# A change to a kernel

A Trainium2 kernel in Tile. Each change is traced through the code before it is run; then its result is given, and at the end why.

## The inputs

From the reference program:

~~~python
D_MODEL = 1024
BATCH = 1
SEQ = 512
DEPTH = 2
N_A_LAYERS = DEPTH // 2
N_B_LAYERS = DEPTH - N_A_LAYERS
HG_EXPAND = 128
HG_HEADS = D_MODEL // HG_EXPAND
HG_DV = D_MODEL // HG_HEADS
HG_CHUNK = 32
ATT_HEAD_DIM = 64
ATT_Q_HEADS = D_MODEL // ATT_HEAD_DIM
ATT_KV_HEADS = 2
ATT_GROUP = ATT_Q_HEADS // ATT_KV_HEADS
WINDOW = 128
D_FF = 2816
CONV_WIDTH = 3
EPS = 1e-6
F32 = jnp.float32
GRID_W = 64
CTX_LEN = 256
N_MIXERS = 4
Q_BLOCK = 128
NORM_EPS = 1e-6
NEG_INF = -1e30
ROPE_BASE = 10000.0
ROPE_DIM = 64
MLA_HEADS = 8
MLA_Q_RANK = 384
MLA_KV_RANK = 256
MLA_NOPE = 128
MLA_ROPE = ROPE_DIM
MLA_V = 128
MLA_WIDTH = MLA_HEADS * MLA_V
HY_WIDTH = D_MODEL
HY_ORDER = 2
HY_SHORT = 3
HY_EMB = 33
HY_BANDS = (HY_EMB - 1) // 2
HY_FILT_HIDDEN = 64
HY_DECAY_TARGET = 1e-2
HY_FAST_DECAY = 0.3
HY_SLOW_DECAY = 1.5
SWA_Q_HEADS = 16
SWA_KV_HEADS = 4
SWA_GROUP = SWA_Q_HEADS // SWA_KV_HEADS
SWA_HEAD_DIM = ROPE_DIM
SWA_WINDOW = 128
SWA_WIDTH = SWA_Q_HEADS * SWA_HEAD_DIM
def setup_inputs(seed=0):
    out = dict(first_inputs(seed))
    for name, value in second_inputs(seed + 1).items():
        if name != "x":
            out[name + "_2"] = value
    return out
def setup_inputs(seed=0):
    import zlib
    import numpy as np
    out = dict(_drawn_inputs(seed))
    spreads = {}
    factors = {'hg_norm': 2.819,
     'hg_lb_logits': 6.912,
     'hg_out_norm': 4.362,
     'kv_norm': 8.0,
     'attn_norm': 8.0,
     'attn_sinks': 2.993,
     'ffn_norm': 3.039,
     'ffn_conv_b': 4.276,
     'final_norm': 2.858,
     'ctx_2': 7.584,
     'c_ctx_2': 3.128,
     'norm_g_2': 8.0,
     'ada_b_2': 7.149,
     'final_g_2': 2.801,
     'mla_q_norm_g_2': 8.0,
     'mla_kv_norm_g_2': 8.0,
     'mla_w_uq_2': 3.449,
     'hy_conv_b_2': 8.0,
     'hy_filt_freq_2': 8.0}
    for name, (base, spread) in spreads.items():
        noise = np.random.default_rng([zlib.crc32(name.encode()), seed]).standard_normal(out[name].shape)
        drawn = base * np.exp(spread * noise) if base else spread * noise
        out[name] = __import__('jax').numpy.asarray(drawn.astype(out[name].dtype))
    for name, factor in factors.items():
        out[name] = (out[name] * factor).astype(out[name].dtype)
    return out
~~~

## The kernel

This version passes the check below. Parts that the changes do not touch are left out, as marked.

~~~python
import math
from contextlib import ExitStack, contextmanager
import numpy as np
import concourse.bacc as bacc
import concourse.bass as bass
import concourse.tile as tile
from concourse import mybir
from concourse.bass_utils import run_bass_kernel_spmd
F32 = mybir.dt.float32
F32R = mybir.dt.float32r
I32 = mybir.dt.int32
U8 = mybir.dt.uint8
AF = mybir.ActivationFunctionType
ALU = mybir.AluOpType
AX = mybir.AxisListType
PSUM = bass.MemoryType.PSUM
P = 128
T = 512
D = 1024
KD = D // P
NT = T // P
EPS = 1e-6
DFF = 2816
NFF = DFF // P
HFF = NFF // 2
WU = 1024
SLOPES = 2.0 ** (-8.0 * np.arange(1, 17) / 16)
class Vecs:
    def __init__(self):
        self.cols = []
        self.at = {}
        self.n = 0
    def add(self, name, v):
        v = np.asarray(v).reshape(-1)
        k = v.size // P
        self.at[name] = (self.n, k)
        self.cols.append(v.reshape(k, P).T)
        self.n += k
def w_feat(w):
    k, n = w.shape
    return np.ascontiguousarray(w.reshape(k // P, P, n // P, P).transpose(2, 1, 0, 3)).reshape(n // P, P, k)
def w_tok(w, cols, kper):
    k, n = w.shape
    a = w.reshape(k // P // kper, kper, P, n // cols, cols).transpose(3, 0, 2, 1, 4)
    return np.ascontiguousarray(a).reshape(n // cols, k // P // kper, P, kper * cols)
def x_feat(x):
    t, d = x.shape
    return np.ascontiguousarray(x.T.reshape(d // P, P, t).transpose(1, 0, 2))
# ... lines 49 to 162 left out
def build(nc, tc, a, vat, out, ctx, stop=None):
    def pool(name, space=None):
        if space is None:
            return ctx.enter_context(tc.tile_pool(name=name, bufs=1))
        return ctx.enter_context(tc.tile_pool(name=name, bufs=1, space=space))
    cp = pool("const")
    sp = pool("sb")
    dp = ctx.enter_context(tc.tile_pool(name="dram", bufs=1, space=bass.MemoryType.DRAM))
    phase = [None, None, None]
    cnt = [0]
    BUFS = dict(xh=8, xl=8, raw=3, whi=3, wlo=3, sq=2, sqt=2)
    def sb(tag, n=512, dt=F32, bufs=None):
        cnt[0] += 1
        if tag in ("t", "rb"):
            return phase[0].tile([P, n], dt, name=f"{tag}_{cnt[0]}", tag=tag, bufs=phase[2][tag])
        return sp.tile([P, n], dt, name=f"{tag}_{cnt[0]}", tag=tag, bufs=bufs or BUFS[tag])
    def pt(tag, n=512, dt=F32, bufs=1):
        cnt[0] += 1
        return phase[0].tile([P, n], dt, name=f"{tag}_{cnt[0]}", tag=tag, bufs=bufs)
    def ppair(bufs):
        return pt("ph", 512, F32R, bufs), pt("pl", 512, F32R, bufs)
    @contextmanager
    def in_phase(name, **banks):
        with tc.tile_pool(name=name, bufs=1, reuse_waits="tile") as p_:
            with tc.tile_pool(name=name + "_ps", bufs=1, space=PSUM, reuse_waits="tile") as q_:
                phase[:] = p_, q_, dict(dict(t=6, rb=1), **banks)
                yield
    fill = [None]
    @contextmanager
    def filler(name):
        with tc.tile_pool(name=name, bufs=1, reuse_waits="tile") as p_:
            fill[0] = p_
            yield
    def fl(tag, n=512, dt=F32, bufs=1):
        cnt[0] += 1
        return fill[0].tile([P, n], dt, name=f"{tag}_{cnt[0]}", tag=tag, bufs=bufs)
    def small(n=4):
        cnt[0] += 1
        return sp.tile([P, n], F32, name=f"sm_{cnt[0]}", tag=f"sm{n}", bufs=8 if n == 8 else 24)
    def ps(tag="acc", n=512):
        cnt[0] += 1
        if isinstance(phase[2][tag], str):
            tag = phase[2][tag]
        return phase[1].tile([P, n], F32, name=f"{tag}_{cnt[0]}", tag=tag, bufs=phase[2][tag])
    def const(name, shape, dt=F32):
        t = cp.tile(shape, dt, name=name)
        nc.sync.dma_start(t, a[name])
        return t
    vec = const("vec", list(a["vec"].shape))
    def vcol(name, k=0):
        o, n = vat[name]
        return vec[:, o + k : o + k + 1]
    def vall(name):
        o, n = vat[name]
        return vec[:, o : o + n]
    h = [cp.tile([P, T], F32, name=f"h{k}") for k in range(KD)]
    ones = cp.tile([P, P], F32, name="ones")
    nc.gpsimd.memset(ones, 1.0)
    def wload(src, n):
        raw = sb("raw", WU)
        nc.sync.dma_start(raw[:, :n], src)
        hi = sb("whi", WU, F32R)
        nc.scalar.copy(hi[:, :n], raw[:, :n])
        lo = sb("wlo", WU, F32R)
        nc.vector.tensor_sub(lo[:, :n], raw[:, :n], hi[:, :n].bitcast(F32))
        return hi, lo
    def mm3(dst, wh, wl, xh, xl, first, last):
        nc.tensor.matmul(dst, wh, xh, start=first, stop=False)
        nc.tensor.matmul(dst, wh, xl, start=False, stop=False)
        nc.tensor.matmul(dst, wl, xh, start=False, stop=last)
    def proj_feat(src, xs):
        ks = len(xs)
        acc = ps()
        parts = -(-ks * P // WU)
        per = -(-ks // parts)
        for k0 in range(0, ks, per):
            k1 = min(ks, k0 + per)
            wh, wl = wload(src[:, k0 * P : k1 * P], (k1 - k0) * P)
            for k in range(k0, k1):
                c = slice((k - k0) * P, (k - k0 + 1) * P)
                mm3(acc, wh[:, c], wl[:, c], xs[k][0], xs[k][1], k == 0, k == ks - 1)
        return acc
    def proj_tok_q(src, xs):
        ws = [wload(src[i], 1024) for i in range(2)]
        for t_ in range(NT):
            s = slice(t_ * P, (t_ + 1) * P)
            acc = ps()
            for k in range(KD):
                wh, wl = ws[k // 4]
                c = slice((k % 4) * 256, (k % 4 + 1) * 256)
                xh, xl = xs[k]
                nc.tensor.matmul(acc[:, :256], xh[:, s], wh[:, c], start=k == 0, stop=False)
                nc.tensor.matmul(acc[:, :256], xl[:, s], wh[:, c], start=False, stop=False)
                nc.tensor.matmul(acc[:, :256], xh[:, s], wl[:, c], start=False, stop=k == KD - 1)
            yield t_, acc[:, :256]
    def proj_tok(src, xs, tags, before=None):
        accs = [ps(tg) for tg in tags]
        for kk in range(KD // 2):
# ... lines 261 to 263 left out
            for j in range(2):
                k = 2 * kk + j
                c = slice(j * 512, (j + 1) * 512)
                for t_ in range(NT):
                    s = slice(t_ * P, (t_ + 1) * P)
                    xh, xl = xs[k]
                    nc.tensor.matmul(accs[t_], xh[:, s], wh[:, c], start=k == 0, stop=False)
                    nc.tensor.matmul(accs[t_], xl[:, s], wh[:, c], start=False, stop=False)
                    nc.tensor.matmul(accs[t_], xh[:, s], wl[:, c], start=False, stop=k == KD - 1)
        return accs
    def split(src, scale=None, dst=None):
        hi, lo = dst or (sb("xh", 512, F32R), sb("xl", 512, F32R))
        if scale is None:
            nc.scalar.copy(hi, src)
            nc.vector.tensor_sub(lo, src, hi.bitcast(F32))
        else:
            nc.scalar.activation(hi, src, AF.Copy, scale=scale)
            nc.vector.scalar_tensor_tensor(lo, src, scale, hi.bitcast(F32), ALU.mult, ALU.subtract)
        return hi, lo
    def rsqrt(dst, x, n):
        y = small(n)
        nc.vector.tensor_scalar(y.bitcast(I32), x.bitcast(I32), 1, None, ALU.logical_shift_right)
        nc.vector.tensor_scalar(y.bitcast(I32), y.bitcast(I32), -1, 0x5F3759DF, ALU.mult, ALU.add)
        for i in range(3):
            u = small(n)
            nc.vector.scalar_tensor_tensor(u, y, -0.5, x, ALU.mult, ALU.mult)
            nc.vector.tensor_mul(u, u, y)
            o = dst if i == 2 else small(n)
            nc.vector.scalar_tensor_tensor(o, u, 1.5, y, ALU.add, ALU.mult)
            y = o
    def sumsq(tiles, scales=None, n=T, tag="sq"):
        acc = sb(tag)[:, :n]
        for k, t_ in enumerate(tiles):
            q = sb("sqt")[:, :n] if k else acc
            nc.scalar.activation(q, t_, AF.Square, scale=1.0 if scales is None else scales[k])
            if k:
                nc.vector.tensor_add(acc, acc, q)
        return acc
    def tok_sums(acc, nt=NT):
        s = ps("aux0")
        for c in range(nt):
            nc.tensor.matmul(s[:, c : c + 1], acc[:, c * P : (c + 1) * P], ones[:, 0:1], start=True, stop=True)
        return s
    def bcast(rt, nt=NT, r=None):
        b = ps("aux0")
        for c in range(nt):
            dg = sb("dg", P, bufs=4)
            nc.vector.tensor_scalar(dg, ident, rt[:, c : c + 1], None, ALU.mult)
            nc.tensor.matmul(b[:, c * P : (c + 1) * P], ones, dg, start=True, stop=True)
        if r is None:
            r = sb("rb")
        nc.vector.tensor_copy(r[:, : nt * P], b[:, : nt * P])
        return r
    def transpose4(dst, srcs):
        for c, src in enumerate(srcs):
            nc.tensor.transpose(dst[:, c * P : (c + 1) * P], src, ident)
    def rms_rt(acc, n=D, nt=NT):
        s = tok_sums(acc, nt)
        v = small(nt)
        nc.vector.tensor_scalar(v, s[:, :nt], 1.0 / n, EPS, ALU.mult, ALU.add)
        rt = small(nt)
        rsqrt(rt, v, nt)
        return rt
    def rms_stats(tiles, n=D):
        rt = rms_rt(sumsq(tiles), n)
        return rt, bcast(rt)
    def add_h(n, acc):
        nc.vector.tensor_add(h[n], h[n], acc)
    def finish():
        for k in range(KD):
            nc.sync.dma_start(out[:, k, :], h[k])
    with in_phase("hgrn", acc=2, aux0=2, aux1=2, aux2=2, t=4):
        xs = []
        def load_x(kk):
            for k in (2 * kk, 2 * kk + 1):
                nc.scalar.dma_start(h[k], a["xT"][:, k, :])
                xs.append(split(h[k], vcol("hg_norm", k)))
        TOKA = ("aux1", "aux1", "aux2", "aux2")
        TOKB = ("aux0", "aux0", "aux1", "aux1")
# ... lines 343 to 348 left out
        lb = cp.tile([P, 4, KD], F32, name="lb")
# ... lines 350 to 355 left out
        def values(accs):
            for t_ in range(NT):
                v[t_][0] = pt("pv", bufs=8)
                nc.scalar.activation(v[t_][0], accs[t_], AF.Copy, scale=rts[:, t_ : t_ + 1])
        sg = [[None] * 2 for _ in range(NT)]
        def gates(accs):
            for t_ in range(NT):
                sg[t_][0] = pt("sgt", bufs=8)
                nc.scalar.activation(sg[t_][0], accs[t_], AF.Silu, scale=rt[:, t_ : t_ + 1])
        def second_half(dst, src, tag, func, r_, qt):
            for t_, acc in proj_tok_q(a[src][qt], xs):
                if qt == 0:
                    dst[t_][1] = pt(tag, bufs=8)
                nc.scalar.activation(dst[t_][1][:, qt * 256 : qt * 256 + 256], acc, func, scale=r_[:, t_ : t_ + 1])
        values(v0)
        def forgets(n):
            acc = proj_feat(a["hg_f"][n], xs)
            f = pt("hT", bufs=6)
            nc.vector.tensor_mul(f, acc, rb)
            nc.scalar.activation(f, f, AF.Sigmoid)
            nc.vector.tensor_scalar(f, f, oml[:, n : n + 1], l0[:, n : n + 1], ALU.mult, ALU.add)
            return f
        def queries(n):
            acc = proj_feat(a["hg_q"][n], xs)
            u = sb("t")
            nc.vector.tensor_mul(u, acc, rb)
            Q = pt("hQ", bufs=4)
            nc.scalar.activation(Q, u, AF.Silu)
            return Q
        SD = [pt(f"SD{i}").rearrange("p (c t) -> p c t", c=NT) for i in range(3)]
        for t_ in SD:
            nc.gpsimd.memset(t_, 0.0)
        zs = []
        Fs, Qs = {}, {}
        def inputs_of(i):
            for n in (2 * i, 2 * i + 1):
                Fs[n] = forgets(n)
            for n in (2 * i, 2 * i + 1):
                Qs[n] = queries(n)
        def head(n):
            aux = f"aux{n % 3}"
            Q = Qs.pop(n)
            Tt = Fs.pop(n)
            K = pt("hK", bufs=3)
            nc.scalar.activation(K, Tt, AF.Identity, bias=ones[:, 0:1], scale=-1.0)
            S = SD[n % 3]
            So = pt("hS", 512, bufs=3)
            S1 = pt("hS1", 256, bufs=3)
            def diag():
                sc = ps(aux)
                for c in range(NT):
                    cs = slice(c * P, (c + 1) * P)
                    nc.tensor.matmul(sc[:, cs], K[:, cs], Q[:, cs], start=True, stop=True)
                return sc.rearrange("p (c t) -> p c t", c=NT)
            def masked(m):
                nc.vector.copy_predicated(S, masks[:, m : m + 1, :].broadcast_to([P, NT, P]), diag())
# ... lines 412 to 415 left out
            while b < T:
# ... lines 417 to 419 left out
                elif b <= 64:
                    sc = diag()
                    for r0 in range(0, P, 2 * b):
                        nc.scalar.copy(S[r0 : r0 + b, :, r0 + b : r0 + 2 * b], sc[r0 : r0 + b, :, r0 + b : r0 + 2 * b])
                elif b == 128:
                    sc = ps(aux)
                    for j in range(2):
                        ks = slice(2 * j * P, (2 * j + 1) * P)
                        qs = slice((2 * j + 1) * P, (2 * j + 2) * P)
                        nc.tensor.matmul(sc[:, j * P : (j + 1) * P], K[:, ks], Q[:, qs], start=True, stop=True)
                    nc.scalar.copy(S1, sc[:, :256])
                else:
                    sc = ps(aux)
                    for j in range(2):
                        nc.tensor.matmul(sc[:, j * 256 : (j + 1) * 256], K[:, j * P : (j + 1) * P], Q[:, 256:], start=True, stop=True)
                    nc.scalar.copy(So, sc)
                nb = T // b
                if nb > 2:
                    tv = Tt.rearrange("p (n two b) -> p n two b", two=2, b=b)
                    qv = Q.rearrange("p (n two b) -> p n two b", two=2, b=b)
                    kv = K.rearrange("p (n two b) -> p n two b", two=2, b=b)
                    if b == 128:
                        nc.vector.tensor_scalar(qv[:, 1, 1, :], qv[:, 1, 1, :], tv[:, 1, 0, 0:1], None, ALU.mult)
                        nc.vector.tensor_scalar(kv[:, 0, 0, :], kv[:, 0, 0, :], tv[:, 0, 1, 0:1], None, ALU.mult)
                    else:
                        nc.vector.tensor_mul(qv[:, :, 1, :], qv[:, :, 1, :], tv[:, :, 0, 0:1].broadcast_to([P, nb // 2, b]))
                        nc.vector.tensor_mul(kv[:, :, 0, :], kv[:, :, 0, :], tv[:, :, 1, 0:1].broadcast_to([P, nb // 2, b]))
                        nc.vector.tensor_mul(tv[:, :, 0, 0], tv[:, :, 0, 0], tv[:, :, 1, 0])
                b *= 2
# ... lines 449 to 456 left out
                    else:
                        o0 = sc_ * 256 + (tt - 2) * P
                        blk = So[:, o0 : o0 + P]
                    nc.tensor.matmul(o[:, tt * P : (tt + 1) * P], blk, v[sc_][half][:, cc], start=sc_ == 0, stop=sc_ == tt)
            return o
        def head_out(n, o):
            aux = f"aux{n % 3}"
            half, cc = n // 4, slice((n % 4) * P, (n % 4 + 1) * P)
            ss = small()
            z = pt(f"z{n % 3}")
            for tt in range(NT):
                nc.scalar.activation(z[:, tt * P : (tt + 1) * P], o[:, tt * P : (tt + 1) * P], AF.Square, accum_out=ss[:, tt : tt + 1])
            vv = small()
            nc.vector.tensor_scalar(vv, ss, 1.0 / P, EPS, ALU.mult, ALU.add)
            ro = small()
            rsqrt(ro, vv, NT)
            z = pt(f"z{n % 3}")
            zt = ps(aux)
            for tt in range(NT):
                cs = slice(tt * P, (tt + 1) * P)
                nc.vector.scalar_tensor_tensor(z[:, cs], o[:, cs], ro[:, tt : tt + 1], sg[tt][half][:, cc], ALU.mult, ALU.mult)
                nc.tensor.transpose(zt[:, cs], z[:, cs], ident)
            zf = pt("zf", bufs=8)
            nc.scalar.activation(zf, zt, AF.Copy, scale=vcol("hg_on"))
            zs.append(zf)
        inputs_of(0)
        gates(proj_tok(a["hg_g0"], xs, TOKB))
        extra = {0: (v, "hg_i1", "pv", AF.Copy, rts, 0), 1: (v, "hg_i1", "pv", AF.Copy, rts, 1), 2: (sg, "hg_g1", "sgt", AF.Silu, rt, 0)}
        for n in range(KD):
            if n % 2 == 0 and n + 2 < KD:
                inputs_of(n // 2 + 1)
            o = head(n)
            if n < 6:
                head_out(n, o)
            if n in extra:
                second_half(*extra[n])
            if n == 6:
                o6 = o
        second_half(sg, "hg_g1", "sgt", AF.Silu, rt, 1)
        head_out(6, o6)
        head_out(7, o)
        zs = [split(z_) for z_ in zs]
        for n in range(KD):
            acc = proj_feat(a["hg_o"][n], zs)
            add_h(n, acc)
    if stop == "A":
        return finish()
    def ffn(l, filler, ticks):
        rt, rb = rms_stats(h)
        xs = [split(h[k], vcol(f"ffn_norm{l}", k)) for k in range(KD)]
        for half in range(2):
            prods = []
            for j in range(HFF):
                n = half * HFF + j
                acc = proj_feat(a[f"up{l}"][n, 0], xs)
                g = sb("t")
                nc.vector.tensor_mul(g, acc, rb)
                c = sb("t")
                nc.scalar.activation(c, g, AF.Identity, bias=vcol(f"cb{l}", n), scale=vcol(f"cw{l}2", n))
                for d in (1, 2):
                    nc.vector.scalar_tensor_tensor(c[:, d:], g[:, : T - d], vcol(f"cw{l}{2 - d}", n), c[:, d:], ALU.mult, ALU.add)
                nc.scalar.activation(c, c, AF.Silu)
                nc.vector.tensor_mul(c, c, rb)
                acc = proj_feat(a[f"up{l}"][n, 1], xs)
                p = g
                nc.vector.tensor_mul(p, acc, c)
                prods.append(split(p, None, ppair(11)))
                for _ in range(ticks[0]):
                    next(filler, None)
            for n in range(KD):
                acc = proj_feat(a[f"dn{l}"][half, n], prods)
                add_h(n, acc)
                for _ in range(ticks[1]):
                    next(filler, None)
        for _ in filler:
            pass
    spec = dp.tile([2, 4, 2, P, 1024], F32, name="spec")
    def dft_tables(which, get):
        res = []
        for i in which:
            raw = sb("raw", WU)
            nc.sync.dma_start(raw[:, :512], a["dft"][i])
            th, tl = get("th", 512, F32R, len(which)), get("tl", 512, F32R, len(which))
            split(raw[:, :512], None, (th, tl))
            res.append([x.rearrange("p (t f) -> p t f", t=2) for x in (th, tl)])
        return res
    def dft(o, tab, xh, xl):
        th, tl = tab
        for ft in range(2):
            fs = slice(ft * P, (ft + 1) * P)
            for t_ in range(2):
                mm3(o[:, ft * 256 : ft * 256 + 256], th[:, t_, fs], tl[:, t_, fs], xh[:, t_], xl[:, t_], t_ == 0, t_ == 1)
    def filters():
        tabs = dft_tables((0, 1, 2, 3), fl)
        x = fl("fko", 1024, bufs=2)[:, :512]
        nc.sync.dma_start(x[:33, :], a["hf_x"])
        ws = []
        for i in range(3):
            w_ = fl(f"hw{i}", P if i == 2 else 64)
            nc.sync.dma_start(w_[: 33 if i == 0 else 64, :], a[f"hf_w{i}"])
            ws.append(w_)
        bf = fl("hbf", 6)
        nc.sync.dma_start(bf, a["hf_bf"])
        fbs = fl("hfbs", 3)
        nc.vector.tensor_mul(fbs, bf[:, 3:6], bf[:, 0:3])
        MAGIC = 12582912.0
        C1 = 6.28125
        C2 = float(np.float32(2 * math.pi - C1))
        C3 = float(2 * math.pi - C1 - float(np.float32(2 * math.pi - C1)))
        yield
        for i in range(3):
            kk, m = (33 if i == 0 else 64), (P if i == 2 else 64)
            o = ps("aux0")
            nc.tensor.matmul(o[:m, :], ws[i][:kk, :m], x[:kk, :], start=True, stop=True)
            arg, n_ = fl("fh", 1024)[:, :512], fl("fo", 1024)[:, :512]
            ar, nr = arg[:m, :], n_[:m, :]
            nc.vector.tensor_scalar(ar, o[:m, :], bf[:m, 3 + i : 4 + i], fbs[:m, i : i + 1], ALU.mult, ALU.add)
            nc.vector.tensor_scalar(nr, ar, 1.0 / (2 * math.pi), MAGIC, ALU.mult, ALU.add)
            nc.vector.tensor_scalar(nr, nr, MAGIC, None, ALU.subtract)
            for c_ in (C1, C2, C3):
                nc.vector.scalar_tensor_tensor(ar, nr, -c_, ar, ALU.mult, ALU.add)
            nc.vector.tensor_scalar(ar, ar, 3.1415925, -3.1415925, ALU.min, ALU.max)
            x = fl("fko", 1024, bufs=2)[:, :512]
            nc.scalar.activation(x[:m, :], ar, AF.Sin)
            yield
        hd, hh = fl("hd", 512, F32R), fl("fob", 512, F32R)
        nc.scalar.copy(hd[:64, :], x[:64, :])
        nc.scalar.copy(hh[64:, :], x[64:, :])
        nc.vector.tensor_sub(hd[64:, :], x[64:, :], hh[64:, :].bitcast(F32))
        for ch in range(4):
            dec = fl("dec", 1024)
            nc.sync.dma_start(dec, a["hf_dec"][ch])
            for o_ in range(2):
                wr = fl("hwo", 512)
                nc.sync.dma_start(wr, a["hf_wo"][o_, ch])
                for pm in range(2):
                    w_ = fl("hwc", 256)
                    nc.vector.tensor_tensor(w_, wr[:, :256], wr[:, 256:], ALU.subtract if pm else ALU.add)
                    w2h, w2l = fl("hwh", 256, F32R), fl("hwl", 256, F32R)
                    split(w_, None, (w2h, w2l))
                    fh, fo = fl("fh", 1024, F32R), fl("fo", 1024, F32R)
                    for hf in range(2):
                        o = ps("aux1")
                        for t_ in range(2):
                            ts_ = slice((2 * hf + t_) * P, (2 * hf + t_ + 1) * P)
                            os = o[:, t_ * 256 : t_ * 256 + 256]
                            nc.tensor.matmul(os, hd[:, ts_], w2h, start=True, stop=False)
                            nc.tensor.matmul(os, hd[:, ts_], w2l, start=False, stop=True)
                        hs = slice(hf * 512, hf * 512 + 512)
                        v_ = fl("fv", 512)
                        nc.vector.tensor_mul(v_, o, dec[:, hs])
                        if pm == 0 and hf == 0:
                            bs = slice(o_ * D + ch * 256, o_ * D + ch * 256 + 256)
                            brow = fl("hbr", 256)
                            nc.sync.dma_start(brow[0:1, :], a["hf_bias"][:, bs])
                            nc.vector.scalar_tensor_tensor(v_[0:1, :256], brow[0:1, :], 1.0 / T, v_[0:1, :256], ALU.mult, ALU.add)
                        split(v_, None, (fh[:, hs], fo[:, hs]))
                        yield
                    f4, o4 = (x_.rearrange("p (e t c) -> p e t c", e=2, t=2) for x_ in (fh, fo))
                    pe_, po_ = ps("aux0"), ps("aux0")
                    dft(pe_, tabs[2 * pm], f4[:, 0], o4[:, 0])
                    dft(po_, tabs[2 * pm + 1], f4[:, 1], o4[:, 1])
                    yield
                    ob = fl("fob", 512)
                    nc.scalar.copy(ob, po_)
                    ko = fl("fko", 1024, bufs=2)
                    nc.vector.tensor_add(ko[:, :512], pe_, ob)
                    if pm:
                        nc.vector.tensor_tensor(ko[:, 512:], ob, pe_, ALU.subtract)
                    else:
                        nc.vector.tensor_tensor(ko[:, 512:], pe_, ob, ALU.subtract)
                    nc.sync.dma_start(spec[o_, ch, pm], ko)
                    yield
    with in_phase("ffn0", acc=4, aux0=2, aux1=2, t=5), filler("filt"):
        ffn(0, filters(), (2, 2))
    if stop == "B":
        return finish()
    def stacked(x, tags):
        res = []
        for i in range(2):
            own, oth = slice(64 * i, 64 * i + 64), slice(64 - 64 * i, 128 - 64 * i)
            st = tags()
            nc.scalar.copy(st[own, :], x[own, :])
            nc.vector.tensor_sub(st[oth, :], x[own, :], st[own, :].bitcast(F32))
            res.append(st)
        return res
    with in_phase("swa", acc=2, aux0=1, sc=2, tp=2, pv=1, t=4):
        rt, rb = rms_stats(h)
        big = [pt(f"big{i}", KD * T, F32R).rearrange("p (j t) -> p j t", j=KD) for i in range(2)]
        xkv = [split(h[k], vcol("kv_norm", k), (big[0][:, k], big[1][:, k])) for k in range(KD)]
        alibi = pt("alibi", 256)
        nc.sync.dma_start(alibi, a["alibi"])
        sinks = pt("sinks", 16)
        nc.sync.dma_start(sinks, a["sinks"])
        acc = proj_feat(a["wk"][0], xkv)
        kT = sb("t")
        nc.vector.tensor_mul(kT, acc, rb)
        acc = proj_feat(a["wv"][0], xkv)
        vT = sb("t")
        nc.vector.tensor_mul(vT, acc, rb)
        kl = pt("kl", T, F32R)
        kh = [pt(f"kh{i}", T, F32R) for i in range(2)]
        for i in range(2):
            own, oth = slice(64 * i, 64 * i + 64), slice(64 - 64 * i, 128 - 64 * i)
            nc.scalar.copy(kh[i][own, :], kT[own, :])
            nc.scalar.copy(kh[i][oth, :], kT[own, :])
            nc.vector.tensor_sub(kl[own, :], kT[own, :], kh[i][own, :].bitcast(F32))
        vps = ps("tp")
        transpose4(vps, [vT[:, c * P : (c + 1) * P] for c in range(NT)])
        vtok = pt("vtok")
        nc.scalar.copy(vtok, vps)
        xs = [split(h[k], vcol("attn_norm", k)) for k in range(KD)]
        oh, ol = [pt(f"big{i}", KD * T, F32R).rearrange("p (j t) -> p j t", j=KD) for i in range(2)]
        def query_tile(j):
            acc = proj_feat(a["wq"][j], xs)
            q = sb("t")
            nc.vector.scalar_tensor_tensor(q, acc, vcol("islope", j), rb, ALU.mult, ALU.mult)
            return stacked(q, lambda: pt("qS", T, F32R, bufs=8))
        def weights(u):
            j, cp_ = u
            m, nm, sd, es, den, rd = (small() for _ in range(6))
            e = []
            for c in (2 * cp_, 2 * cp_ + 1):
                w = P if c == 0 else 2 * P
                s0 = (c + 1) * P - w
                cq = slice(c * P, (c + 1) * P)
                sc = ps("sc")
                for kv in range(2):
                    hd = 8 * kv + j
                    i = 2 * (c % 2) + kv
                    r = slice(64 * kv, 64 * kv + 64)
                    sl = slice(kv * 256, kv * 256 + w)
                    q = qS[j][kv]
                    nc.tensor.matmul(sc[:, sl], q[:, cq], kh[kv][:, s0 : s0 + w], start=True, stop=False)
                    nc.tensor.matmul(sc[:, sl], q[r, cq], kl[r, s0 : s0 + w], start=False, stop=True)
                    et = pt("e", 256, bufs=16)
                    nc.vector.tensor_tensor_reduce(et[:, :w], sc[:, sl], alibi[:, 256 - w :], float(0.125 * SLOPES[hd]), sinks[:, 2 * j + kv : 2 * j + kv + 1], ALU.add, ALU.max, m[:, i : i + 1])
                    e.append((et, w))
            nc.vector.tensor_scalar(nm, m, -1.0, None, ALU.mult)
            snk = sinks[:, 2 * j : 2 * j + 2].rearrange("p (a k) -> p a k", a=1).broadcast_to([P, 2, 2])
            nc.vector.tensor_tensor(sd.rearrange("p (a k) -> p a k", a=2), snk, m.rearrange("p (a k) -> p a k", a=2), ALU.subtract)
            nc.scalar.activation(es, sd, AF.Exp)
            for i, (et, w) in enumerate(e):
                nc.scalar.activation(et[:, :w], et[:, :w], AF.Exp, bias=nm[:, i : i + 1], accum_out=den[:, i : i + 1])
            nc.vector.tensor_add(den, den, es)
            nc.vector.reciprocal(rd, den)
            return e, rd
        outs = {}
        def values_of(u, e, rd):
            j, cp_ = u
            pv = ps("pv", 256)
            for c in (2 * cp_, 2 * cp_ + 1):
                ns = 1 if c == 0 else 2
                tp = ps("tp")
                ee = e[2 * (c % 2) : 2 * (c % 2) + 2]
                transpose4(tp, [et[:, b * P : (b + 1) * P] for et, w in ee for b in range(ns)])
                pT = pt("pT", bufs=4)
                (nc.scalar.copy if c % 2 else nc.vector.tensor_copy)(pT[:, : 2 * ns * P], tp[:, : 2 * ns * P])
                for kv in range(2):
                    o0 = (c % 2) * P + 64 * kv
                    for b in range(ns):
                        st = c + 1 - ns + b
                        nc.tensor.matmul(pv[:, o0 : o0 + 64], pT[:, (kv * ns + b) * P : (kv * ns + b + 1) * P], vtok[:, st * P + 64 * kv : st * P + 64 * kv + 64], start=b == 0, stop=b == ns - 1)
            ot = pt("ot", 256, bufs=3)
            nc.vector.tensor_mul(ot.rearrange("p (i d) -> p i d", i=4), pv.rearrange("p (i d) -> p i d", i=4), rd.rearrange("p (i d) -> p i d", d=1).broadcast_to([P, 4, 64]))
            if cp_ == 0:
                outs[j] = ps("aux0")
            transpose4(outs[j][:, cp_ * 256 : cp_ * 256 + 256], [ot[:, i * P : (i + 1) * P] for i in range(2)])
            if cp_:
                split(outs[j], None, (oh[:, j], ol[:, j]))
        qS = [query_tile(j) for j in range(2)]
        units = [(j, c) for j in range(KD) for c in range(2)]
        pend = []
        for u in units:
            pend.append((u, *weights(u)))
            if len(pend) > 2:
                values_of(*pend.pop(0))
            if u[1] == 0 and u[0] + 2 < KD:
                qS.append(query_tile(u[0] + 2))
        for un in pend:
            values_of(*un)
        os_ = [(oh[:, j, :], ol[:, j, :]) for j in range(KD)]
        for n in range(KD):
            acc = proj_feat(a["wo"][n], os_)
            add_h(n, acc)
    if stop == "C":
        return finish()
    def ada(l, third, vecs, res):
        accs = [fl("aacc", D, bufs=2) for _ in vecs]
        for k in range(KD):
            raw = fl("araw", D, bufs=2)
            nc.sync.dma_start(raw, a["ada"][l, third, k])
            for acc, v_ in zip(accs, vecs):
                if k == 0:
                    nc.vector.tensor_scalar(acc, raw, v_[:, k : k + 1], None, ALU.mult)
                else:
                    nc.vector.scalar_tensor_tensor(acc, raw, v_[:, k : k + 1], acc, ALU.mult, ALU.add)
            yield
        for acc in accs:
            sp_ = ps("aux0")
            for j in range(KD):
                nc.tensor.matmul(sp_[:, j : j + 1], acc[:, j * P : (j + 1) * P], ones[:, 0:1], start=True, stop=True)
            cnt[0] += 1
            o = cp.tile([P, KD], F32, name=f"ada_{cnt[0]}")
            nc.vector.tensor_add(o, sp_[:, :KD], vall(f"ada_b{l}")[:, third * KD : (third + 1) * KD])
            res.append(o)
    def gains(l, sc):
        cnt[0] += 1
        o = cp.tile([P, KD], F32, name=f"gain_{cnt[0]}")
        nc.vector.scalar_tensor_tensor(o, sc, 1.0, vall(f"norm_g{l}"), ALU.add, ALU.mult)
        return o
    def modulated(x, gain, rb, shift, n=T, dst=None, tmp=None):
        hi, lo = dst or (sb("xh", 512, F32R), sb("xl", 512, F32R))
        t_ = sb("sqt")[:, :n] if tmp is None else tmp
        nc.vector.scalar_tensor_tensor(t_, x, gain, rb[:, :n], ALU.mult, ALU.mult)
        nc.scalar.activation(hi[:, :n], t_, AF.Identity, bias=shift)
        nc.vector.scalar_tensor_tensor(lo[:, :n], t_, shift, hi[:, :n].bitcast(F32), ALU.add, ALU.subtract)
        return hi, lo
    mods = {}
    keep = tc.tile_pool(name="keep", bufs=1, reuse_waits="tile")
    kp = keep.__enter__()
    def kt_(tag, n=512, dt=F32, bufs=1):
        cnt[0] += 1
        return kp.tile([P, n], dt, name=f"{tag}_{cnt[0]}", tag=tag, bufs=bufs)
    NC = 256
    NK = T + NC
    xc = []
    def adas():
        sv = [cp.tile([P, KD], F32, name=f"silu_c{i}") for i in range(2)]
        nc.scalar.activation(sv[0], vall("c"), AF.Silu)
        nc.scalar.activation(sv[1], vall("cc"), AF.Silu)
        for third in (1, 0):
            mods[0, third] = []
            yield from ada(0, third, sv, mods[0, third])
        Ac = gains(0, mods[0, 1][1])
        shift_c = mods[0, 0][1]
        ctx_ = []
        for k in range(0, KD, 2):
            t_ = fl("ctx", bufs=4)
            nc.sync.dma_start(t_.rearrange("p (k t) -> p k t", k=2), a["ctxT"][:, k : k + 2])
            ctx_ += [t_[:, :NC], t_[:, NC:]]
        yield
        rtc = rms_rt(sumsq(ctx_, n=NC), nt=2)
        rbc = bcast(rtc, 2, fl("rbc"))
        yield
        cb = [kt_("gs", T, F32R, KD) for _ in range(KD)]
        for k in range(KD):
            o0 = (k % 2) * NC
            dst = cb[k // 2][:, o0 : o0 + NC], cb[4 + k // 2][:, o0 : o0 + NC]
            xc.append(modulated(ctx_[k], Ac[:, k : k + 1], rbc, shift_c[:, k : k + 1], NC, dst, fl("ct", NC)))
            if k % 2:
                yield
        for l, third in ((0, 2), (1, 1), (1, 0), (1, 2)):
            mods[l, third] = []
            yield from ada(l, third, sv[:1], mods[l, third])
    with in_phase("ffn1", acc=4, aux0=2, aux1=2, t=5), filler("ada"):
        ffn(1, adas(), (1, 2))
    if stop == "D":
        keep.__exit__(None, None, None)
        return finish()
    (shift, _), (scale, _), (gate_y,) = (mods[0, i] for i in range(3))
    (shift1,), (scale1,), (gate1,) = (mods[1, i] for i in range(3))
    with in_phase("mla", t=4, rb=2, acc=2, aux0=1, sc=2, tp=1):
        A = gains(0, scale)
        AF_ = cp.tile([P, KD], F32, name="AF_")
        nc.vector.tensor_mul(AF_, A, vall("final_norm"))
        s1 = sumsq(h)
        s2 = sumsq(h, [vcol("final_norm", k) for k in range(KD)])
        rope = pt("rope", 2 * T).rearrange("p (a t) -> p a t", a=2)
        nc.sync.dma_start(rope, a["rope"])
        def two(src, xs_of):
            wh, wl = wload(src, D)
            res = []
            for tag, get, n in (("sc", lambda: xc, NC), ("acc", xs_of, T)):
                o = ps(tag, 1024 if tag == "sc" else 512)
                xx = get()
                for k in range(KD):
                    cs = slice(k * P, (k + 1) * P)
                    mm3(o[:, :n], wh[:, cs], wl[:, cs], xx[k][0][:, :n], xx[k][1][:, :n], k == 0, k == KD - 1)
                res.append(o)
            return res
        xs = []
        rbs = []
        def start():
            if not xs:
                sums = ps("aux0")
                for i, s_ in enumerate((s1, s2)):
                    for c in range(NT):
                        nc.tensor.matmul(sums[:, 4 * i + c : 4 * i + c + 1], s_[:, c * P : (c + 1) * P], ones[:, 0:1], start=True, stop=True)
                v_ = small(8)
                nc.vector.tensor_scalar(v_, sums[:, :8], 1.0 / D, None, ALU.mult)
                nc.vector.tensor_scalar(v_[:, :4], v_[:, :4], EPS, None, ALU.add)
                nc.vector.scalar_tensor_tensor(v_[:, 4:], v_[:, :4], EPS, v_[:, 4:], ALU.mult, ALU.add)
                r_ = small(8)
                rsqrt(r_, v_, 8)
                rb12 = bcast(r_[:, 4:])
                xs.extend(modulated(h[k], AF_[:, k : k + 1], rb12, shift[:, k : k + 1]) for k in range(KD))
                rbs.append(bcast(r_[:, :4]))
            return xs
        ckv, sq = [], [None, None]
        for n in range(2):
            oc, ox = two(a["m_ckv"][n], start)
            lf = pt("knh", NK, bufs=3)
            for i, (o, o0, w_) in enumerate(((ox, 0, T), (oc, T, NC))):
                nc.scalar.activation(lf[:, o0 : o0 + w_], o[:, :w_], AF.Copy, scale=vcol("kvl_norm", n))
                q = sb("t")[:, :w_]
                nc.scalar.activation(q, o[:, :w_], AF.Square)
                if n:
                    nc.vector.tensor_add(q, q, sq[i])
                sq[i] = q
            ckv.append(lf)
        oc, ox = two(a["m_kr"][0], start)
        def roped(dst, o):
            x_ = sb("t")
            for qd in range(4):
                nc.scalar.copy(x_[32 * qd : 32 * qd + 32, :], o[32 * (qd ^ 1) : 32 * (qd ^ 1) + 32, :])
            nc.vector.tensor_mul(dst, o, rope[:, 0])
            nc.vector.tensor_mul(x_, x_, rope[:, 1])
            nc.vector.tensor_add(dst, dst, x_)
        kr = pt("e", NK, bufs=2)
        nc.scalar.copy(kr[:, T:], oc[:, :NC])
        roped(kr[:, :T], ox)
        krs = split(kr, None, (pt("krh", NK, F32R), pt("krl", NK, F32R)))
        rkx = rms_rt(sq[0], 256)
        rkc = rms_rt(sq[1], 256, 2)
        rbk = pt("e", NK, bufs=2)
        bcast(rkx, r=rbk)
        bcast(rkc, 2, r=rbk[:, T:])
        lat = []
        for lf in ckv:
            nc.vector.tensor_mul(lf, lf, rbk)
            lat.append(split(lf, None, (pt("lh", NK, F32R, 2), pt("ll", NK, F32R, 2))))
        cqf, sqa = [], None
        for n in range(3):
            acc = proj_feat(a["m_cq"][n], xs)
            cf = pt("pT", NK, bufs=3)[:, :T]
# ... lines 893 to 900 left out
        gate = []
        cq = []
        for n in range(KD):
            acc = proj_feat(a["m_gate"][n], xs)
# ... lines 905 to 908 left out
            if n == 1:
                rbq = bcast(rms_rt(sqa, 384))
                for cf in cqf:
                    nc.vector.tensor_mul(cf, cf, rbq)
                    cq.append(split(cf, None, (pt("cqh", T, F32R, 3), pt("cql", T, F32R, 3))))
        def mmk(o, wh, wl, w0, xx, cols):
            for k in range(len(xx)):
                cs = slice(w0 + k * P, w0 + (k + 1) * P)
                mm3(o, wh[:, cs], wl[:, cs], xx[k][0][:, cols], xx[k][1][:, cols], k == 0, k == len(xx) - 1)
        def head_pair(i):
            wh, wl = wload(a["m_q"][i], 768)
            qn = []
            for j in range(2):
                acc = ps()
                mmk(acc, wh, wl, 384 * j, cq, slice(0, T))
                qn.append(split(acc))
            wh, wl = wload(a["m_k"][i], 896)
            acc = ps()
            mmk(acc, wh, wl, 0, cq, slice(0, T))
            qr = sb("t")
            roped(qr, acc)
# ... lines 930 to 932 left out
            for j in range(2):
                kh, kl = pt("knh", NK, F32R, 3), pt("knl", NK, F32R, 3)
                for c0, c1 in ((0, T), (T, NK)):
                    acc = ps()
                    mmk(acc[:, : c1 - c0], wh, wl, 384 + 256 * j, lat, slice(c0, c1))
                    split(acc[:, : c1 - c0], None, (kh[:, c0:c1], kl[:, c0:c1]))
                kn.append((kh, kl))
            wh, wl = wload(a["m_v"][i], 512)
            vs = []
            for t_ in range(6):
                acc = ps()
                sl = slice(t_ * P, (t_ + 1) * P)
                for k in range(2):
                    cs = slice(k * 256, (k + 1) * 256)
                    lh, ll = lat[k]
                    nc.tensor.matmul(acc[:, :256], lh[:, sl], wh[:, cs], start=k == 0, stop=False)
                    nc.tensor.matmul(acc[:, :256], ll[:, sl], wh[:, cs], start=False, stop=False)
                    nc.tensor.matmul(acc[:, :256], lh[:, sl], wl[:, cs], start=False, stop=k == 1)
                vt = pt("v", 256, bufs=7)
                nc.scalar.copy(vt, acc[:, :256])
                vs.append(vt)
            return qn, qr, kn, vs
        SCALE = 192.0**-0.5
        def attend(i, prj):
            qn, qr, kn, vs = prj
            for j in range(2):
                hd = 2 * i + j
                rr = slice(64 * j, 64 * j + 64)
                o = ps("aux0")
                for c in range(NT):
                    cs = slice(c * P, (c + 1) * P)
                    sc = ps("sc", 1024)
                    for c0, c1 in ((0, T), (T, NK)):
                        mm3(sc[:, c0:c1], qn[j][0][:, cs], qn[j][1][:, cs], kn[j][0][:, c0:c1], kn[j][1][:, c0:c1], True, False)
                        nc.tensor.matmul(sc[:, c0:c1], qr[j][:, cs], krs[0][:, c0:c1], start=False, stop=False)
                        nc.tensor.matmul(sc[:, c0:c1], qr[j][rr, cs], krs[1][rr, c0:c1], start=False, stop=True)
                    mx, nm, den, rd = small(1), small(1), small(1), small(1)
                    nc.vector.tensor_reduce(mx, sc[:, :NK], AX.X, ALU.max)
                    nc.vector.tensor_scalar(nm, mx, -SCALE, None, ALU.mult)
                    e = pt("e", NK, bufs=2)
                    nc.scalar.activation(e, sc[:, :NK], AF.Exp, bias=nm, scale=SCALE, accum_out=den)
                    nc.vector.reciprocal(rd, den)
                    nc.vector.tensor_scalar(e, e, rd, None, ALU.mult)
                    pT = pt("pT", NK, bufs=3)
                    for s0, s1 in ((0, 4), (4, 6)):
                        tp = ps("tp")
                        transpose4(tp, [e[:, s_ * P : (s_ + 1) * P] for s_ in range(s0, s1)])
                        dst = pT[:, s0 * P : s1 * P]
                        if s0:
                            nc.vector.tensor_copy(dst, tp[:, : (s1 - s0) * P])
                        else:
                            nc.scalar.copy(dst, tp)
                    for s_ in range(6):
                        nc.tensor.matmul(o[:, cs], vs[s_][:, j * P : (j + 1) * P], pT[:, s_ * P : (s_ + 1) * P], start=s_ == 0, stop=s_ == 5)
                nc.vector.tensor_mul(gate[hd], gate[hd], o)
        prj = head_pair(0)
        for i in range(4):
# ... lines 990 to 999 left out
    with in_phase("hyena", acc=2, tr=1, f=4, inv=1, aux0="inv"):
# ... lines 1001 to 1005 left out
        def conv_proj(n, c):
            acc = proj_feat(a["hy_in"][n], xs)
            nc.scalar.activation(c, acc, AF.Identity, bias=vcol("hb", n), scale=vcol("hw1", n))
            nc.vector.scalar_tensor_tensor(c[:, 1:], acc[:, : T - 1], vcol("hw0", n), c[:, 1:], ALU.mult, ALU.add)
            nc.vector.scalar_tensor_tensor(c[:, : T - 1], acc[:, 1:], vcol("hw2", n), c[:, : T - 1], ALU.mult, ALU.add)
            return c
        def long_conv(o_, ch, z, xg):
            zh, zl = pt("zh", 1024, F32R), pt("zl", 1024, F32R)
            zh3, zl3 = (x_.rearrange("p (b c) -> p b c", b=4) for x_ in (zh, zl))
            for j in range(2):
                tp = ps("tr")
# ... lines 1017 to 1023 left out
            Z = []
# ... lines 1025 to 1050 left out
            for j in range(2):
# ... lines 1052 to 1059 left out
                ov = o.rearrange("p (two t) -> p t two", two=2)
                z2, x2 = (x_.rearrange("p (t two) -> p t two", two=2) for x_ in (z[j], xg[j]))
                nc.vector.tensor_mul(z2, x2, ov)
        z = []
        def values_of(ch):
            z.extend(conv_proj(2 * ch + j, pt("zv", bufs=8)) for j in range(2))
            return [conv_proj(8 + 2 * ch + j, pt("x", bufs=6)) for j in range(2)]
        x1 = values_of(0)
        zs = []
        def out_proj(n, w, k0, k1):
            acc = ps()
            for k in range(k0, k1):
                wh, wl, w0 = w
                cs = slice(w0 + (k - k0) * P, w0 + (k - k0 + 1) * P)
                mm3(acc, wh[:, cs], wl[:, cs], zs[k][0], zs[k][1], k == k0, k == k1 - 1)
            nc.vector.scalar_tensor_tensor(h[n], acc, gate1[:, n : n + 1], h[n], ALU.mult, ALU.add)
# ... lines 1076 to 1101 left out
def trace(nc, a, vat, out, stop=None):
    with tile.TileContext(nc) as tc:
        with ExitStack() as ctx:
            build(nc, tc, a, vat, out, ctx, stop)
def kernel(**inputs):
    arrays, vat = layout(inputs)
    nc = bacc.Bacc("TRN2", target_bir_lowering=False, num_devices=1)
    aps = {}
    for name, v in arrays.items():
        aps[name] = nc.dram_tensor(f"in_{name}", v.shape, mybir.dt.from_np(v.dtype), kind="ExternalInput").ap()
    out = nc.dram_tensor("out_y", (P, KD, T), F32, kind="ExternalOutput").ap()
    trace(nc, aps, vat, out)
    r = run_bass_kernel_spmd(nc, [{f"in_{n}": v for n, v in arrays.items()}], core_ids=[0])
    y = np.asarray(r.results[0]["out_y"])
    return np.ascontiguousarray(y.transpose(2, 1, 0)).reshape(1, T, D)
~~~

## The check

Each version is built for the chip and then run in the instruction-level simulator with its race detector on. The run must end, and the outputs must be finite and agree with the reference within bounds. A version can fail by a data race, a semaphore race, a deadlock, NaN or inf, wrong values, a read of memory that it has not written, or a refusal by the build. The simulator fills memory that was never written with NaN and refuses most reads of bytes that still belong to an earlier tile. Tile gives a tile its slot at its first write; tiles of one tag take their slots in the order in which the code first writes them, while other ready work may be reordered; a deadlock over slots is found when the kernel is built. The race detector takes semaphore waits and drains, with what follows from them, as order. Queue order serves between TensorE's matmuls and transposes, except in the row-tile case below; on another engine it does not order a compute instruction's write after an earlier compute instruction's read, whatever the distance. It also counts as data races, when nothing orders them, two engines on one PSUM bank and 32-partition quadrant, reads included; two matmuls from different row tiles of one tiling mode into one bank and quadrant; and two Pool instructions in which different Q7 cores both read or both write the same 16 partitions, the cores being counted from each operand's start partition. A wait on an engine's compute instruction covers its earlier compute instructions. Most reads of SBUF or PSUM bytes last written under another tensor's name are refused, padding included.

## Change 1, to the kernel above

~~~diff
--- before.py
+++ after.py
@@ -654,13 +654,13 @@
         acc = proj_feat(a["wv"][0], xkv)
         vT = sb("t")
         nc.vector.tensor_mul(vT, acc, rb)
-        kl = pt("kl", T, F32R)
-        kh = [pt(f"kh{i}", T, F32R) for i in range(2)]
+        kh, kl = ([pt(f"{x_}{i}", T, F32R) for i in range(2)] for x_ in ("kh", "kl"))
         for i in range(2):
             own, oth = slice(64 * i, 64 * i + 64), slice(64 - 64 * i, 128 - 64 * i)
             nc.scalar.copy(kh[i][own, :], kT[own, :])
             nc.scalar.copy(kh[i][oth, :], kT[own, :])
-            nc.vector.tensor_sub(kl[own, :], kT[own, :], kh[i][own, :].bitcast(F32))
+            nc.gpsimd.memset(kl[i][oth, :].bitcast(F32), 0.0)
+            nc.vector.tensor_sub(kl[i][own, :], kT[own, :], kh[i][own, :].bitcast(F32))
         vps = ps("tp")
         transpose4(vps, [vT[:, c * P : (c + 1) * P] for c in range(NT)])
         vtok = pt("vtok")
@@ -682,13 +682,14 @@
                 cq = slice(c * P, (c + 1) * P)
                 sc = ps("sc")
                 for kv in range(2):
-                    hd = 8 * kv + j
-                    i = 2 * (c % 2) + kv
-                    r = slice(64 * kv, 64 * kv + 64)
                     sl = slice(kv * 256, kv * 256 + w)
                     q = qS[j][kv]
                     nc.tensor.matmul(sc[:, sl], q[:, cq], kh[kv][:, s0 : s0 + w], start=True, stop=False)
-                    nc.tensor.matmul(sc[:, sl], q[r, cq], kl[r, s0 : s0 + w], start=False, stop=True)
+                    nc.tensor.matmul(sc[:, sl], q[:, cq], kl[kv][:, s0 : s0 + w], start=False, stop=True)
+                for kv in range(2):
+                    hd = 8 * kv + j
+                    i = 2 * (c % 2) + kv
+                    sl = slice(kv * 256, kv * 256 + w)
                     et = pt("e", 256, bufs=16)
                     nc.vector.tensor_tensor_reduce(et[:, :w], sc[:, sl], alibi[:, 256 - w :], float(0.125 * SLOPES[hd]), sinks[:, 2 * j + kv : 2 * j + kv + 1], ALU.add, ALU.max, m[:, i : i + 1])
                     e.append((et, w))
~~~

### Trace

1. Hunks.
- Hunk 1: the shared `kl` becomes two tiles, tags `kl0` and `kl1`, each [128, 512] F32R, bufs 1, in the "swa" pool. A GpSimd memset zeroes `kl[i][oth, :]` through an F32 bitcast. `tensor_sub` writes `kl[i][own, :]`.
- Hunk 2: the second score matmul contracts over 128 partitions (`q[:, cq]`, `kl[kv][:, s0 : s0 + w]`) instead of 64. The loop splits: four matmuls into `sc` (tag "sc", 2 PSUM banks), then both reduces. `r` goes; `hd`, `i`, `sl` are recomputed.

2. Is every byte of `kl[i]` written under its own name before it is read? i=0: own 0:64 by `tensor_sub`, oth 64:128 by the memset. i=1: own 64:128, oth 0:64. Both cover all 512 columns. Reads: c=0 gives w=128, s0=0, columns 0:128; c=1 gives 0:256; c=2 gives 128:384; c=3 gives 256:512. All lie inside written bytes.

3. Values. `stacked` puts q_hi on `own` and q_lo on `oth`. Before, the second matmul gave q_hi·k_lo over `r` = own. Now it gives q_hi·k_lo on own plus q_lo·0 on oth. q_lo is finite, so the added terms are exact zeros. All-zero bytes mean 0.0 under F32 or F32R.

4. PSUM written-bits with the new order. `sc` is [128, 512] fp32, 2 KiB, one bank. Sequence for c=1: kv0 start=True on columns 0:256, kv0 accumulate, kv1 start=True on 256:512, kv1 accumulate. Does the second start spoil kv0? The Trainium skill, page "PSUM — Partial Sum Buffer", states that a first matmul clears the bits over the bank, not the data. The kv0 group ends with `stop=True` before kv1 starts, and no later matmul touches 0:256, so its sum stays. For c=0 the groups use 0:128 and 256:384; the reduces read only `sl`, so the unwritten 128:256 and 384:512 are never read.

5. Row tiles in one bank. Before, the bank took a 128-row matmul and a 64-row one at row 0 or 64, with a reduce traced between kv0 and kv1. Now no reduce stands between the groups, so could two row tiles collide? `q[:, cq]`, `kh[kv][:, ...]` and `kl[kv][:, ...]` all start at partition 0 and span 128. One tile position, for which queue order on TensorE counts as order.

6. Engines on the bank. Both reduces follow all four matmuls in the trace; Tile makes them wait on the writes to `sc`. They are two reads on VectorE alone. With bufs 2, c=2 reuses the slot of c=0 after its release, which depends only on those reduces. They need `et` slots: four per unit, at most three units pending (`len(pend) > 2`), 12 of 16. The order of `e.append` and of first writes to tag "e" is still kv0, kv1.

7. Pool neighbours. The two new memsets are consecutive on GpSimd: `kl0` partitions 64:128, then `kl1` partitions 0:64. For these two memsets, which only write and write different tiles, a race needs different Q7 cores writing the same 16 partitions. These ranges are disjoint, and counted from each start partition both use cores 0 to 3. Against earlier printed Pool work: the `ones` and `SD` memsets cover 0:128 from partition 0, so partitions 64:128 had cores 4 to 7, while the `kl0` memset counts them as 0 to 3. Are they unordered? Those tiles were read long before: `SD` through `head` into `h`, in the "hgrn" phase. The `kl0` memset takes a slot in a `reuse_waits="tile"` pool and waits for earlier holders of those bytes in "ffn0", which come after that work. Whether lines left out in head or layout add Pool work is not printed.

8. Legality. The memset target is SBUF, 64 partitions from 64 or 0, 4-byte elements. The memset and the `tensor_sub` write disjoint partitions of one tile. `tensor_sub` inputs `kT[own]` and `kh[i][own]` start in the same quadrant. An F32-typed write into an F32R matmul operand is new in the printed code; the Trainium skill does not say the build refuses or allows it. This remains a residual risk, not a shown fault.

9. Space. Growth is one tile, 512 × 4 = 2048 bytes per partition. The total cannot be formed from the printed lines.

10. Weighing. No certain fault appears. Possible ones, in order met: a build refusal over space or the F32 memset into F32R, then a Pool race on the offset memset. The riskiest new access is the 128-row read of `kl[kv]`, closed by `nc.gpsimd.memset(kl[i][oth, :].bitcast(F32), 0.0)`. The version should pass.

Verdict before the run: it passes the check (chance of passing: 72 in 100).

### Result

The version passed the check.

## Why change 1 passed

A near version failed with a data race:

~~~text
PsumBankConflict: PSUM bank conflict (core 0): PE WRITE(sc_1239_6715) and the earlier PE WRITE(sc_1239_6715) both use PSUM bank 5, partitions 0-31, and nothing orders them: the earlier instruction is PE instruction #3777 and engine PE is only synchronized with PE instructions through #3751. PSUM collision: two Tensor Engine matmuls from different row tiles (stationary operands at SBUF partitions 0 and 64, tiling mode 64x128) write the same PSUM bank quadrant (partitions 0-127 and 0-127) without ordering. The PE array runs different row tiles of one tiling mode concurrently; on trn2 this is NRT error 1004 (PSUM_COLLISION) at 4 or more fp32 columns per matmul and silently wrong sums at 1-2 col [cut]
~~~

From that version to this one:

~~~diff
--- before.py
+++ after.py
@@ -655,11 +655,11 @@
         vT = sb("t")
         nc.vector.tensor_mul(vT, acc, rb)
-        kl = pt("kl", T, F32R)
-        kh = [pt(f"kh{i}", T, F32R) for i in range(2)]
+        kh, kl = ([pt(f"{x_}{i}", T, F32R) for i in range(2)] for x_ in ("kh", "kl"))
         for i in range(2):
             own, oth = slice(64 * i, 64 * i + 64), slice(64 - 64 * i, 128 - 64 * i)
             nc.scalar.copy(kh[i][own, :], kT[own, :])
             nc.scalar.copy(kh[i][oth, :], kT[own, :])
-            nc.vector.tensor_sub(kl[own, :], kT[own, :], kh[i][own, :].bitcast(F32))
+            nc.gpsimd.memset(kl[i][oth, :].bitcast(F32), 0.0)
+            nc.vector.tensor_sub(kl[i][own, :], kT[own, :], kh[i][own, :].bitcast(F32))
         vps = ps("tp")
         transpose4(vps, [vT[:, c * P : (c + 1) * P] for c in range(NT)])
@@ -683,9 +683,8 @@
                 sc = ps("sc")
                 for kv in range(2):
-                    r = slice(64 * kv, 64 * kv + 64)
                     sl = slice(kv * 256, kv * 256 + w)
                     q = qS[j][kv]
                     nc.tensor.matmul(sc[:, sl], q[:, cq], kh[kv][:, s0 : s0 + w], start=True, stop=False)
-                    nc.tensor.matmul(sc[:, sl], q[r, cq], kl[r, s0 : s0 + w], start=False, stop=True)
+                    nc.tensor.matmul(sc[:, sl], q[:, cq], kl[kv][:, s0 : s0 + w], start=False, stop=True)
                 for kv in range(2):
                     hd = 8 * kv + j
~~~

The weak place is the bank behind `sc = ps("sc")`: both kv groups write it, and after the loop split no reduce stands between them. The rule comes from the Trainium skill, page "PSUM — Partial Sum Buffer", and the message repeats it: two matmuls from different row tiles of one tiling mode must not write one bank and quadrant at once, and software must order them.

The near version had the split loop but kept `nc.tensor.matmul(sc[:, sl], q[r, cq], kl[r, s0 : s0 + w], ...)`, with `r` = 0:64 and then 64:128. The message reports two PE writes to `sc_1239_6715`, bank 5, stationary operands at partitions 0 and 64, tiling mode 64x128, the earlier being #3777 with PE synchronized only through #3751. These are the kv0 and kv1 low-part matmuls: they are the only printed 64-row matmuls that write one `sc` tile from both partition 0 and partition 64. In the original kernel the same line was protected by the `tensor_tensor_reduce` traced between them: it waited for kv0, and kv1's write to that bank waited for it.

Here `q[:, cq], kl[kv][:, s0 : s0 + w]` spans 128 partitions from 0, so all four matmuls share one row tile and queue order serves. `nc.gpsimd.memset(kl[i][oth, :].bitcast(F32), 0.0)` makes the added 64 rows written and zero, so q_lo adds nothing; no run of a version without it is shown.

The trace in hindsight. Step 5 decided it: it named the reduce that the split removes from between the groups and closed the risk with the 128-partition operands, which is the fault the near version shows. Steps 2 and 3 closed the wider read of `kl[kv]`. The order claimed in step 7 for the `kl0` memset against the `ones` and `SD` memsets rested on a guess about slot reuse after "ffn0" and on left-out lines. The result settles that the build accepts the F32 memset into an F32R tile and the extra 2048 bytes per partition, and that the detector reports no Pool race. It settles nothing about the chip.

To carry over. When a change moves a PSUM read out from between matmul groups that share a bank, compare the start partition and row count of each stationary operand, since that read may have been the only order between two row tiles. When a 64-row matmul is widened to 128 rows, check that the added rows of the other operand are written as zeros under the new tile's name.
